# A change to a kernel

A Trainium2 kernel in raw Bass. Each change is traced through the code before it is run; then its result is given, and at the end why.

## The inputs

From the reference program:

~~~python
D_MODEL = 1024
BATCH = 1
SEQ = 512
DEPTH = 2
D_NSA = 512
D_LRU = 512
D_CONV = 512
D_MIX = D_NSA + D_LRU + D_CONV
HEAD_DIM = 64
N_HEADS = D_NSA // HEAD_DIM
N_KV = 2
N_REP = N_HEADS // N_KV
KV_W = N_KV * HEAD_DIM
L_CMP = 32
S_CMP = 16
CMP_HIDDEN = 256
L_SLC = 64
K_SEL = 16
WINDOW = 512
Q_BLOCK = 128
N_BRANCH = 3
ROPE_THETA = 10000.0
LRU_BLOCKS = 8
LRU_BLOCK_W = D_LRU // LRU_BLOCKS
LRU_CONV = 4
LRU_C = 8.0
CONV_K = 31
EPS = 1e-6
NEG = -1e30
FORCE = 1e4
COL_SIZES = (D_NSA, KV_W, KV_W, KV_W, KV_W, KV_W, KV_W, N_HEADS * N_BRANCH,
             D_NSA, D_LRU, D_LRU, D_CONV, D_CONV, D_CONV)
N_IN = D_NSA * 2 + KV_W * 6 + N_HEADS * N_BRANCH + D_LRU * 2 + D_CONV * 3
GRID_W = 64
MEM_LEN = 256
NEG_2 = -1e30
A_HEADS = 8
A_KV_HEADS = 2
B_HEADS = 8
B_KV_HEADS = 2
B_WINDOW = 128
C_HEADS = 8
C_Q_RANK = 256
C_KV_RANK = 128
C_NOPE = 64
C_ROPE = 32
C_V = 64
D_HEADS = 8
D_WIN_R = 8
D_WIN_C = 16
X_HEADS = 4
X_HEAD_DIM = 128
IN_AB = sum(AB_SIZES)
def setup_inputs(seed=0):
    out = dict(first_inputs(seed))
    for name, value in second_inputs(seed + 1).items():
        if name != "x":
            out[name + "_2"] = value
    return out
def setup_inputs(seed=0):
    import zlib
    import numpy as np
    out = dict(_drawn_inputs(seed))
    spreads = {}
    factors = {'norm_g': 3.485,
     'b_gate': 8.0,
     'cmp_pos': 8.0,
     'lru_b_a': 8.0,
     'lru_b_i': 8.0,
     'conv_dw_b': 3.587,
     'conv_ln_g': 6.511,
     'conv_ln_b': 7.163,
     'g_mix_2': 3.475,
     'g_qa_2': 8.0,
     'g_ka_2': 8.0,
     'sink_b_2': 64.0,
     'g_cq_2': 8.0,
     'g_ckv_2': 8.0,
     'rpb_d_2': 6.407,
     'g_xq_2': 7.287,
     'g_mem_2': 4.42}
    for name, (base, spread) in spreads.items():
        noise = np.random.default_rng([zlib.crc32(name.encode()), seed]).standard_normal(out[name].shape)
        drawn = base * np.exp(spread * noise) if base else spread * noise
        out[name] = __import__('jax').numpy.asarray(drawn.astype(out[name].dtype))
    for name, factor in factors.items():
        out[name] = (out[name] * factor).astype(out[name].dtype)
    return out
~~~

## The kernel

This version passes the check below. Parts that the changes do not touch are left out, as marked.

~~~python
from contextlib import ExitStack
import numpy as np
import concourse.bass as bass
from concourse import mybir
F32 = mybir.dt.float32
F32R = mybir.dt.float32r
I32 = mybir.dt.int32
ALU = mybir.AluOpType
ACT = mybir.ActivationFunctionType
AX = mybir.AxisListType
P = 128
T = 512
# ... lines 13 to 16 left out
HD = 64
# ... lines 18 to 22 left out
LRU_K = 4
# ... lines 24 to 32 left out
RAW_RING = 7
# ... lines 34 to 37 left out
LN_TILES = 44
NORM_LAG = 3
LOW_LAG = 2
E_RING = 6
# ... lines 42 to 49 stand in the diff
HEAD_KINDS = ("q", "z_nsa", "qn", "qr")
class Strip:
    def __init__(self, part, kind, idx, weight, layer, col, chunks, operand, width=P, cols=T, twice=False, stat=None):
        self.part, self.kind, self.idx, self.weight, self.layer = part, kind, idx, weight, layer
# ... lines 54 to 57 left out
        if kind in HEAD_KINDS:
# ... lines 59 to 65 left out
def plan():
    strips = []
    def add(*a, **k):
        strips.append(Strip(*a, **k))
    for l in range(LAYERS):
# ... lines 71 to 78 stand in the diff
                add(("B", l), "cmp1", tuple(i), "cmp_w1", (l, i[0]), P * i[1], 16, ("cmp", l, i[0]), cols=2 * N_CMP)
            elif kind == "d":
                add(("B", l), "cmp2", i[0], "cmp_w2", (l, i[0]), 0, 2, ("hid", l, i[0]), width=HD, cols=2 * N_CMP, twice=True)
            else:
                add(("B", l), kind, i[0], "w_in", l, COLS[kind] + P * i[0], DC, ("h1", l))
# ... lines 84 to 87 left out
    for l in range(LAYERS):
        if l == 0:
            for m in (1, 0):
                base = 768 * m
                add(("AB", 0), "kn" if m == 0 else "kr", 0, "w_in_ab_2", 0, base + 512, DC, ("h2", l))
                for c in range(4):
                    add(("AB", 0), "qn" if m == 0 else "qr", c, "w_in_ab_2", 0, base + P * c, DC, ("h2", l))
# ... lines 95 to 143 left out
for _l in range(LAYERS):
    PARAMS += [(("norm_g", _l), 8), (("b_gate", _l), 1), (("cmp_pos", _l), 64), (("lru_conv_w", _l), 16),
               (("lru_conv_b", _l), 4), (("lru_b_a", _l), 4), (("lru_b_i", _l), 4), (("dw_w", _l), 4 * CONV_K),
# ... lines 147 to 167 left out
def build(nc, stream, x_in, mem_in, pos_in, par_in, const_in, extra_in, lruw_in, bias_in, out, counts):
    STRIPS, PIECES, _ = plan()
    new = {}
    first_pass = counts is None
    with ExitStack() as ctx:
# ... lines 173 to 179 left out
        def mark(topic, key=None, by=1):
            seen = new.setdefault(topic, {})
            seen["#"] = seen.get("#", 0) + by
            assert key is None or key not in seen, (topic, key)
            if key is not None:
                seen[key] = seen["#"]
            return sem(topic), by
        def after(topic, key=None):
            if key is None:
                return sem(topic), new[topic]["#"]
            if first_pass:
                return sem(topic), 1
            return sem(topic), counts[topic][key]
# ... lines 193 to 207 left out
        ybuf = sb("ybuf", [P, 12, T])
# ... lines 209 to 212 left out
        sp8 = sb("sp8", [P, 8])
        small = sb("small", [P, 192])
# ... lines 215 to 219 left out
        TEMP = 11 * T
        temp = sb("temp", [P, TEMP])
        def tmp(i, n=T):
            return temp[:, i * T:i * T + n]
        bank = [ctx.enter_context(nc.psum_tensor(f"bank{i}", [P, T], F32)) for i in range(8)]
# ... lines 225 to 227 left out
        def PR(name, l=0, i=0, w=1):
            a, _ = PARAM_AT[(name, l)]
            return par[:, a + i:a + i + w]
# ... lines 231 to 254 left out
        def tiles(part):
# ... lines 256 to 259 left out
            if kind == "NSA":
                for j in range(4):
                    for i, br in [(None, 0)] + [(i, br) for i in range(NT) for br in (1, 2)]:
                        for r in range(2):
                            h = j + 4 * r
                            rows = slice(HD * r, HD * r + HD)
                            t = dict(scale=HD ** -0.5, sink=None, size=18, width=HD, y=ybuf[:, j, :], chunks=[j], r=r)
# ... lines 267 to 280 left out
            elif kind in ("A2", "B2", "C2", "D2"):
                half = part[1]
                heads = range(8) if kind in ("A2", "B2") else range(4)
                for j in range(len(heads) // 2):
                    for i in range(NT):
                        for r in range(2):
# ... lines 287 to 289 left out
                            ks, mask, sink, scale, yc = slice(0, T), None, None, HD ** -0.5, j
                            if kind in ("A2", "B2"):
# ... lines 292 to 294 left out
                                if kind == "B2":
# ... lines 296 to 299 left out
                                    sink = PR("sink", 0, h)
                                    yc = 4 + j
                            elif kind == "C2":
                                rows = slice(0, 96)
                                q = qk(side_hi, side_lo, h, rows, qs)
                                v, kchunk, scale, yc = h, 4 + h, 96 ** -0.5, 2 * half + j
# ... lines 306 to 312 left out
                            out.append(dict(q=q, k=k, nk=nk, mask=mask, scale=scale, sink=sink, gate=None, pv=pv, cmp=False, r=r,
                                            size=2, pos=r, width=HD, y=ybuf[:, yc, qs], chunks=[yc], qs=slice(0, P), start=True, stop=True))
            else:
                for pair in range(2):
                    for i in range(NT):
                        for r in range(2):
# ... lines 319 to 322 left out
                            out.append(dict(q=q, k=k, nk=MEM, mask=None, scale=P ** -0.5, sink=None, gate=None, cmp=False, r=r,
                                            pv=[vx[:, h, b, :] for b in range(MEM // P)], size=2, pos=r, width=P, start=True, stop=True,
                                            y=ybuf[:, 2 * pair:2 * pair + 2, qs], chunks=[2 * pair, 2 * pair + 1]))
# ... lines 326 to 331 left out
        vx = ybuf[:, 8:10, :].rearrange("p a b -> p (a b)").rearrange("p (h b d) -> p h b d", h=4, b=2)
        def extra(name):
            a = {"rotc": 0, "band": P, "colmask": P + 384}[name]
# ... lines 335 to 342 stand in the diff
        vraw = [tmp(4), tmp(5)]
        cmpf = temp[:, 6 * T:6 * T + 1024]
        hid = temp[:, 8 * T:8 * T + 124].rearrange("p (c n) -> p c n", c=2)
        vcr = temp[:, 8 * T + 124:8 * T + 186]
        kcr = temp[:, 8 * T + 186:8 * T + 248]
        gsb = temp[0:24, 9 * T:10 * T]
        hs, hm, vcb = [tmp(6), tmp(7)], tmp(5), tmp(9)
        krb = tmp(10)
        E = [tmp(i) for i in range(E_RING)]
        PT = [tmp(E_RING + i) for i in range(PT_RING)]
        gbuf = [tmp(0), tmp(1)]
        upb, actf = tmp(2), tmp(3)
        mstd = tmp(5, MEM)
        def col(i):
            return small[:, i:i + 1]
        def rope_units(s):
            if s.kind in ("q", "qn"):
                return [(C("rot"), s.idx)]
            if s.kind in ("k_s", "kn"):
# ... lines 362 to 364 left out
            if s.kind == "k_w":
                return [(C("rot"), 5)]
            if s.kind == "k_c":
# ... lines 368 to 380 left out
        for l in range(LAYERS):
            PROGRAM += [("norm", ("h1", l), "norm_g", l), ("strips", ("A", l)), ("strips", ("B", l)), ("end",),
# ... lines 383 to 386 left out
        for l in range(LAYERS):
# ... lines 388 to 390 left out
            else:
                PROGRAM += [("norm", ("h2", l), "g_mix", l)]
                for half in range(2):
                    PROGRAM += ([("bias", 1)] if half else []) + [("strips", ("DN", half)), ("end",), ("attend", ("D2", half))]
# ... lines 395 to 408 left out
        for l in range(LAYERS):
            FACTOR.update({("A", l): ("h1", l), ("AB", 0) if l == 0 else ("DN", 0): ("h2", l), ("XK", l): ("mem", l),
# ... lines 411 to 428 left out
        TURNS = [s.n for s in STRIPS if s.kind in ("v_s", "v_w", "v", "vd", "ukv", "xv")]
# ... lines 430 to 433 left out
        for step in PROGRAM:
            if step[0] == "attend":
                ts = tiles(step[1])
                family = {"NSA": ("mix", step[1][1]), "X2": ("mix3", step[1][1]), "AB2": ("mix2", 0)}.get(step[1][0], ("mix2", 1))
                for t in ts:
                    t["a"], t["g"] = at_tile, at_group
                    banks = SCORES if step[1][0] == "NSA" and at_tile - ts[0]["a"] < LN_TILES else SCORES + (0,)
                    t["bank"] = banks[(at_tile - ts[0]["a"]) % len(banks)]
                    t["held"] = held.get(t["bank"])
                    held[t["bank"]] = at_tile
                    t["first"], t["last"] = t["pos"] == 0, t["pos"] == t["size"] - 1
                    at_tile += 1
                    at_group += t["last"]
# ... lines 447 to 464 left out
        def XV(h):
            return temp[:, (6 * T + MEM * h):(6 * T + MEM * h + MEM)]
        def mixed(name, k):
            return ybuf[:, mixed_chunk(name, k), :]
# ... lines 469 to 504 left out
        LN_MEAN, LN_V, LN_R, LN_T = small[:, 76:80], small[:, 64:68], small[:, 68:72], small[:, 72:76]
        def sums_of(name):
# ... lines 507 to 513 left out
            return (buf, total, n, 4 * (m or f),
                    small[:, a:a + n], small[:, a + 4:a + 4 + n], small[:, a + 8:a + 8 + n])
        def turn_src(s):
            if s.kind == "v_s" or s.kind == "v" and s.idx == 0:
                return vraw[0], (0, 1)
            if s.kind == "v":
                return tmp(9), (2, 3)
            if s.kind == "v_w":
# ... lines 522 to 529 left out
        def HN(n):
            s = STRIPS[n]
            return raws[n % 4] if s.kind in ("qn", "kn") else LAT(s.kind, s.idx)
        def head_sums(n):
            k = STRIPS[n].kind
            w = 2 if k in ("qn", "kn") else 1
            a = 88 + 24 * (n % 2)
            return (w, {"cq": 256, "ckv": P}.get(k, HD)) + tuple(small[:, a + 8 * i:a + 8 * i + NT * w] for i in range(3))
        def first_strip(name):
            return next(s.n for s in STRIPS if s.operand == name)
        def ends_norm(s):
            return s.kind in ("qn", "kn", "ckv") or s.kind == "cq" and s.idx == 1
        def LAT(kind, c):
            return ybuf[:, c if kind == "cq" else 2, :]
        def NM(a):
            return col(16 + a % E_RING)
        def sums(t):
# ... lines 547 to 550 left out
            return small[:, at:at + w], small[:, at + SUMS:at + SUMS + w]
        def pair_sums(t):
            at, w = 136 + 8 * (t["a"] // 2 % 3), 8 if t["cmp"] else 2
            return small[:, at:at + w], small[:, at + SUMS:at + SUMS + w]
        def pair_rows(t):
            at = T * (t["a"] % E_RING)
            return temp[:, at:at + 2 * T].rearrange("p (r c) -> p r c", r=2)[:, :, 0:NT * CMP_PAD].rearrange("p r (b n) -> p r b n", b=NT)
# ... lines 558 to 563 left out
        def direct(s):
            if s.kind in ("qd", "xq"):
                c = s.idx
                return side_hi[:, c, :], side_lo[:, c, :]
            if s.kind == "kd":
                return side_hi[:, 4 + s.idx, :], side_lo[:, 4 + s.idx, :]
            c, a = 4 + s.idx // 2, MEM * (s.idx % 2)
# ... lines 571 to 577 stand in the diff
                    stage(n - 1 - i)
        def flush(rng, *after_strip):
            for n in range(rng[-1] + 1, rng[-1] + 1 + len(after_strip)):
                for i, stage in enumerate(after_strip):
                    if rng[0] <= n - 1 - i <= rng[-1]:
                        stage(n - 1 - i)
        block = ctx.enter_context(nc.Block())
        @block.sync
        def _(sp):
            sp.dma_start(par[:, :], par_in).then_inc(*mark("par_in", 0, 16))
            def load(p):
                q = PIECES[p]
                at, m, w = q.at, q.m, q.w
                if p >= RAW_RING:
                    last = p - RAW_RING
                    sp.wait_ge(*after("weights_used" if PIECES[last].whole else split_topic(last), last))
# ... lines 594 to 602 left out
            sp.dma_start(ybuf[:, 1, :].bitcast(I32), pos_in.partition_broadcast(P)).then_inc(*mark("pos_in", 0, 16))
            for p in range(STRIPS[2].pieces[0], len(PIECES)):
                load(p)
            for c in range(DC):
                sp.wait_ge(*after("y_out", c))
                sp.dma_start(out[P * c:P * c + P, :], ybuf[:, c, :]).then_inc(*mark("stored", c, 16))
            sp.wait_ge(*after("stored"))
        @block.tensor
        def _(pe):
# ... lines 612 to 663 left out
            def side(n):
# ... lines 665 to 667 left out
                if s.kind not in ("qn", "kn"):
# ... lines 669 to 675 left out
                        ins = pe.transpose(bank[4 + s.turn % 2][:, P * b:P * b + P], src[:, P * b:P * b + P], ident)
                    ins.then_inc(*mark("v_turned", s.turn))
                if s.kind == "cmp2" and s.idx == 1:
                    pe.wait_ge(*after("strip_taken", n))
# ... lines 680 to 694 stand in the diff
                    for i in range(NT):
                        ins = pe.transpose(bank[6][:, 24 * i:24 * i + 24], gsb[:, P * i:P * i + P], ident[0:24, 0:24])
                    ins.then_inc(*mark("gates_turned", l))
            def rotate(n):
                s = STRIPS[n]
                for u in s.units:
                    rot, _ = UNITS[u]
                    pe.wait_ge(*after("head_normed" if s.kind in ("qn", "kn") else "strip_taken", n))
# ... lines 703 to 707 left out
            def head_sum(n):
# ... lines 709 to 714 left out
                if s.kind in ("ckv", "qn"):
                    pe.wait_ge(*after("head_mean", n - 1))
                for i in range(NT):
                    for p in parts:
                        ins = pe.matmul(bank[2][:, w * i:w * i + w], hs[p % 2][:, P * i:P * i + P], ones, start=(p == parts[0]), stop=(p == n))
# ... lines 720 to 725 stand in the diff
                pe.wait_ge(*after("head_factor", n))
                if s.kind in ("ckv", "qn"):
                    pe.wait_ge(*after("head_used", n - 1))
# ... lines 729 to 733 left out
            def later(n):
                if STRIPS[n].kind in ("qn", "kn"):
                    rotate(n)
            def attend(part):
# ... lines 738 to 766 left out
                def value(t, b):
                    a, r = t["a"], t["r"]
                    out = bank[6 + t["g"] % 2]
                    last = b == len(t["pv"]) - 1
# ... lines 771 to 773 left out
                    else:
                        dst = out[HD * r:HD * r + HD, t["qs"]] if t["width"] == HD else out[:, P * r:P * r + P]
                        ins = pe.matmul(dst, t["pv"][b], PT[a % PT_RING][:, P * b:P * b + P], start=t["start"] and b == 0, stop=t["stop"] and last)
                    if last:
# ... lines 778 to 819 left out
            def pe_end(k):
                pe.drain().then_inc(*mark("part_ended_pe", ("P", k)))
                pe.wait_ge(*after("part_ended_act", ("A", k)))
                pe.wait_ge(*after("part_ended", ("D", k)))
            seen = set()
            for step in PROGRAM:
                kind = step[0]
                if kind == "strips":
                    rng = part_range(STRIPS, step[1])
                    name = FACTOR.get(step[1])
                    for n in rng:
                        between = {}
                        if name is not None and n == rng[0] + 1:
# ... lines 833 to 835 left out
                        stages(n, rng, side, late, later)
                    flush(rng, side, late, later)
# ... lines 838 to 845 left out
        def _(act):
# ... lines 847 to 859 left out
            def high(name, k, src, scale=1.0):
                act.activation(operand(name, k)[0], src, ACT.Copy, scale=scale).then_inc(*mark("operand_high", (name, k)))
# ... lines 862 to 866 left out
            def norm(name, g, l, last):
                if name in LAST_USE:
                    act.wait_ge(*after("weights_used", last_of(LAST_USE[name])))
                for c in range(DC):
                    if c == DC - 1 and last in DEFER:
                        evac(part_range(STRIPS, last)[-1])
# ... lines 873 to 878 left out
                    high(name, c, x_t[:, c, :], PR(g, l, c))
# ... lines 880 to 883 left out
            def factor_root(name):
# ... lines 885 to 888 left out
                act.activation(r, v, ACT.Sqrt).then_inc(*mark("norm_root", name))
# ... lines 890 to 893 left out
            def evac(n):
                s = STRIPS[n]
                k = s.kind
                if k in ("z_lru", "z_conv", "z_nsa"):
                    c = s.idx + {"z_nsa": 0, "z_lru": 4, "z_conv": 8}[k]
                    act.wait_ge(*after("strip_taken", n))
                    act.activation(ybuf[:, c, :], ybuf[:, c, :], ACT.Silu).then_inc(*mark("z_silu", n))
                elif k == "glu_b":
                    act.wait_ge(*after("strip_taken", n))
                    act.activation(gb, gb, ACT.Sigmoid).then_inc(*mark("glu_sig", n))
                elif k == "g":
                    act.wait_ge(*after("strip_taken", n))
                    act.activation(gsb, gsb, ACT.Sigmoid, bias=PR("b_gate", s.layer)[0:24, :]).then_inc(*mark("gates_sig", s.layer))
                elif k in ("qn", "kn", "cq", "ckv"):
                    act.wait_ge(*after("strip_taken", n))
                    if k == "ckv" or k == "qn" and s.idx >= 1:
                        act.wait_ge(*after("head_sum", n - 1 if k == "ckv" else n - 2))
                    act.activation(hs[n % 2], HN(n), ACT.Square).then_inc(*mark("head_squares", n))
                elif k == "cmp1":
                    kv, c = s.idx
                    act.wait_ge(*after("strip_taken", n))
                    act.activation(hid[:, c, :], hid[:, c, :], ACT.Silu).then_inc(*mark("cmp_silu", (s.layer, c)))
                elif k == "pw2":
                    act.wait_ge(*after("strip_taken", n))
                    high(("mix", s.layer), 8 + s.idx, mixed(("mix", s.layer), 8 + s.idx))
                elif k == "resid" and s.stat is not None:
                    act.wait_ge(*after("strip_taken", n))
                    if s.stat == ("h2", 0):
# ... lines 922 to 924 left out
                        act.activation(x, x, ACT.Copy, scale=PR("final_g", 0, s.idx)).then_inc(*mark("x_gained", s.idx))
                        act.wait_ge(*after("x_gained", s.idx))
                    square(s.stat, s.idx, x_t[:, s.idx, :])
                    if s.part[0] == "OUT2":
# ... lines 929 to 931 left out
                        high(("mem", l), c, mem_t[:, c, :], PR("g_mem", l, c))
                        square(("mem", l), c, mem_t[:, c, :])
                elif k == "cmp2" and s.idx == 0:
                    act.wait_ge(*after("strip_taken", n))
                    act.activation(kc_hi[:, :, 0:N_CMP], kcr.rearrange("p (g n) -> p g n", g=2), ACT.Copy
                                   ).then_inc(*mark("kc_high", s.layer[0]))
# ... lines 938 to 952 left out
            def side(n):
                s = STRIPS[n]
                if ends_norm(s):
                    _, _, v, r, _ = head_sums(n)
                    act.wait_ge(*after("head_mean", n))
# ... lines 958 to 972 stand in the diff
                    dst = UNITS[u][1]
                    if isinstance(dst, int):
                        rows = 96 if s.kind == "uq" else P
# ... lines 976 to 983 stand in the diff
                    for c in range(2 if s.kind == "cq" else 1):
                        act.wait_ge(*after("lat_in", (s.kind, c)))
# ... lines 986 to 993 stand in the diff
                    a = t["a"]
                    if t["cmp"]:
                        if t["r"] == 1:
                            act.wait_ge(*after("cmp_shifted", a))
                            e = pair_rows(t | {"a": a - 1})
                            act.activation(e, e, ACT.Exp, scale=t["scale"]).then_inc(*mark("exps", a))
# ... lines 1000 to 1004 left out
                    act.activation(e, e, ACT.Exp, bias=m, scale=-1.0, accum_out=total).then_inc(*mark("exps", a))
                    if t["sink"] is not None:
                        act.activation(sinks, t["sink"], ACT.Exp, bias=m).then_inc(*mark("sinks", a))
# ... lines 1008 to 1023 left out
            def extra_stage(kind, l, c=None):
                if kind == "split":
                    split(l, c)
                elif kind == "ln_factor":
                    act.wait_ge(*after("ln_mean_square", l))
                    act.activation(LN_R, LN_V, ACT.Sqrt).then_inc(*mark("ln_root", l))
                elif kind == "ln_silu":
                    act.wait_ge(*after("ln_scaled", (l, c)))
                    act.activation(acc[:, c, :], acc[:, c, :], ACT.Silu, scale=PR("ln_g", l, c), bias=PR("ln_b", l, c)
# ... lines 1033 to 1043 left out
            def sines():
                act.wait_ge(*after("angles", 0))
                act.activation(sin_t[:, :], ybuf[:, 2, :], ACT.Sin).then_inc(*mark("sines", 0))
                act.activation(cos_t[:, :], ybuf[:, 3, :], ACT.Sin).then_inc(*mark("sines", 1))
            def act_end(k):
                act.drain().then_inc(*mark("part_ended_act", ("A", k)))
# ... lines 1050 to 1052 left out
            for at, step in enumerate(PROGRAM):
                kind = step[0]
                if kind == "tables":
                    act.wait_ge(*after("lam_abs", 0))
                    act.activation(small[:, 8:16], small[:, 0:8], ACT.Exp, scale=-1.0).then_inc(*mark("lam_exp", 0))
                    split_to(last_of(0))
                elif kind == "norm":
                    l = step[3]
                    if step[1][0] == "h1":
                        act.dma_start(lruw, lruw_in[l].rearrange("c p m -> p c m")).then_inc(*mark("lruw_in", l, 16))
# ... lines 1063 to 1073 left out
                elif kind == "bias":
# ... lines 1075 to 1079 left out
                elif kind == "strips":
                    rng = part_range(STRIPS, step[1])
                    most = last_of(rng[-1]) if step[1] in BEFORE_ATTENTION else len(PIECES)
                    for n in rng:
                        split_to(min(last_of(n + 1), most))
                        if n == rng[0] and step[1] in FACTOR:
# ... lines 1086 to 1090 left out
                        if step[1] in DEFER and n == rng[-1]:
# ... lines 1092 to 1094 left out
                        stages(n, rng, side, late, later)
                        if step[1] == ("A", 0) and n == rng[0] + 6:
                            sines()
                    else:
                        flush(rng, side, late, later)
# ... lines 1100 to 1110 left out
        def _(dve):
            state = {"split": 0}
            def settle(ins):
                ins.then_inc(*mark("dve_step"))
                dve.wait_ge(*after("dve_step"))
# ... lines 1116 to 1141 left out
            def norm(name, g, l, last):
                for c in range(DC):
                    low(name, c, x_t[:, c, :], PR(g, l, c))
# ... lines 1145 to 1148 left out
                if last in DEFER:
                    for n in part_range(STRIPS, last)[-2:]:
                        side(n)
# ... lines 1152 to 1178 left out
            def evac(n):
# ... lines 1180 to 1183 left out
                if k in ("z_lru", "z_conv", "z_nsa"):
                    c = s.idx + {"z_nsa": 0, "z_lru": 4, "z_conv": 8}[k]
                    scaled(n, ybuf[:, c, :]).then_inc(*mark("strip_taken", n))
                elif k == "u_lru":
                    l, c = s.layer, s.idx
# ... lines 1189 to 1197 stand in the diff
                elif k == "glu_b":
                    scaled(n, gb).then_inc(*mark("strip_taken", n))
                elif k == "glu_a":
                    l, c = s.layer, s.idx
# ... lines 1202 to 1205 left out
                    dve.tensor_tensor(u, u, gb, ALU.mult).then_inc(*mark("glu", (l, c)))
                    dve.wait_ge(*after("glu", (l, c)))
                elif k in ("q", "k_s", "k_w", "k_c", "qr", "kr", "krope"):
# ... lines 1209 to 1212 left out
                elif k in ("v_s", "v_w", "v", "vd"):
                    scaled(n, turn_src(s)[0]).then_inc(*mark("strip_taken", n))
                elif k == "v_c":
# ... lines 1216 to 1218 left out
                elif k in ("qn", "kn", "cq", "ckv"):
# ... lines 1220 to 1222 left out
                elif k == "cmp2":
                    l = s.layer[0]
                    if s.idx == 0:
                        dve.tensor_copy(kcr, src[:, 0:62]).then_inc(*mark("strip_taken", n))
                        dve.wait_ge(*after("kc_high", l))
                        z = small[:, 48:50]
# ... lines 1229 to 1235 left out
                elif k == "pw2":
                    c = 8 + s.idx
                    dve.tensor_tensor(ybuf[:, c, :], src[:, :], ybuf[:, c, :], ALU.mult).then_inc(*mark("strip_taken", n))
# ... lines 1239 to 1275 left out
            def head_norm(n):
                s = STRIPS[n]
                dve.wait_ge(*after("head_spread", n))
                if s.kind in ("qn", "kn"):
                    g, v = PR("g_qa" if s.kind == "qn" else "g_ka"), HN(n)
                    dve.scalar_tensor_tensor(out=v, in0=v, scalar=g, in1=bank[6][:, :], op0=ALU.mult, op1=ALU.mult).then_inc(*mark("head_normed", n))
                    dve.wait_ge(*after("head_normed", n))
                else:
                    for c in range(2 if s.kind == "cq" else 1):
                        g = PR("g_cq", 0, c) if s.kind == "cq" else PR("g_ckv")
# ... lines 1286 to 1291 left out
            def side(n):
# ... lines 1293 to 1295 left out
                if s.kind not in ("qn", "kn"):
                    rope(n)
                if s.kind == "cmp1" and s.idx == (0, 1):
                    cmp_blocks(s.layer[0], 1)
                if s.kind == "pw2":
                    low(("mix", s.layer), 8 + s.idx, mixed(("mix", s.layer), 8 + s.idx))
                if s.kind == "resid" and s.stat == ("h2", 0):
                    add_squares(("first", 0), s.idx)
                if s.kind == "resid" and s.stat is not None:
                    add_squares(s.stat, s.idx)
                    if s.part[0] == "OUT2":
                        name = ("mem", s.part[1])
                        low(name, s.idx, mem_t[:, s.idx, :], PR("g_mem", s.part[1], s.idx))
# ... lines 1309 to 1326 left out
                if s.kind == "cmp2" and s.idx == 1:
                    dve.wait_ge(*after("vc_turned", s.layer[0]))
# ... lines 1329 to 1331 left out
                if s.kind == "g":
                    l = s.layer
# ... lines 1334 to 1337 left out
            def rope(n):
                s = STRIPS[n]
                for u in s.units:
# ... lines 1341 to 1344 left out
                    table = {"qn": "2d", "kn": "2d", "qr": "1d", "kr": "1d", "krope": "c"}.get(s.kind)
# ... lines 1346 to 1351 left out
                    to = rr if dst != "krope" else krb
                    dve.tensor_tensor(to[0:rows, :], src[0:rows, :], cos[0:rows, :], ALU.mult).then_inc(*mark("rope_taken", u))
                    dve.wait_ge(*after("rope_taken", u))
                    dve.tensor_tensor(to[0:rows, :], to[0:rows, :], rt[0:rows, :], ALU.add).then_inc(*mark("roped", u))
# ... lines 1356 to 1359 left out
                    elif dst == "cmp":
                        cmp_blocks(s.layer, 0)
            def later(n):
                if STRIPS[n].kind in ("qn", "kn"):
# ... lines 1364 to 1384 stand in the diff
                pos = PR("cmp_pos", l, 32 * kv, 32).rearrange("p (a k) -> p a k", a=2)
                dst = cmpf[:, 0:992].rearrange("p (k g n) -> p k g n", k=16, g=2)
                for g in range(2):
# ... lines 1388 to 1395 left out
            def attend(part):
                ts, between = ATT[part], extras(part)
                def maxed(t):
# ... lines 1399 to 1413 left out
                    if t["mask"] is not None:
                        ins = dve.tensor_tensor_reduce(e, x, t["mask"], -t["scale"], 3.0e38, ALU.add, ALU.min, MX(a))
                    else:
                        ins = dve.tensor_scalar(e, x, -t["scale"], None, ALU.mult, ALU.min, accum_out=MX(a))
# ... lines 1418 to 1458 left out
                for i in range(len(ts) + OUT_LAG + 1):
# ... lines 1460 to 1465 left out
                    if OUT_LAG <= i < len(ts) + OUT_LAG and ts[i - OUT_LAG]["last"]:
# ... lines 1467 to 1496 left out
            def dve_end(k):
                dve.drain().then_inc(*mark("part_ended", ("D", k)))
                dve.wait_ge(*after("part_ended_pe", ("P", k)))
                dve.wait_ge(*after("part_ended_act", ("A", k)))
            def taps(part, i):
                if part[0] in TAPS:
                    before = 0 if part[0] == "A" else sum(TAPS["A"])
                    a = before + sum(TAPS[part[0]][:i])
                    b = a + TAPS[part[0]][i]
# ... lines 1506 to 1508 left out
                for t in range(a, b):
                    c, j = t // CONV_K, t % CONV_K
                    w = PR("dw_w", l, CONV_K * c + j)
# ... lines 1512 to 1516 left out
                    elif j == 0:
                        settle(dve.tensor_scalar(run, u_conv[:, c, 0:T], w, PR("dw_b", l, c), ALU.mult, ALU.add))
# ... lines 1519 to 1521 left out
            def tables():
                dve.wait_ge(*after("const_in", 0))
                dve.wait_ge(*after("pos_in", 0))
                ang, k, r, rc = (ybuf[:, i, :] for i in range(4))
# ... lines 1526 to 1542 left out
            def decay():
                dve.wait_ge(*after("par_in", 0))
                lam = PR("lru_lam", 0, 0, 8)
                a, e, nl, s, s2, p = (small[:, 8 * i:8 * i + 8] for i in range(6))
# ... lines 1547 to 1557 left out
            for at, step in enumerate(PROGRAM):
                kind = step[0]
                if kind == "tables":
                    decay()
                    split_to(last_of(0))
                elif kind == "norm":
                    l = step[3]
                    norm(step[1], step[2], l, PROGRAM[at - 1][1] if PROGRAM[at - 1][0] == "strips" else None)
                    if step[1][0] == "h1":
                        dve.memset(u_lru[:, 0:LRU_K - 1], 0.0).then_inc(*mark("dve_step"))
# ... lines 1568 to 1570 left out
                elif kind == "bias":
                    dve.drain().then_inc(*mark("bias_free", step[1]))
                elif kind == "strips":
                    rng = part_range(STRIPS, step[1])
                    most = last_of(rng[-1]) if step[1] in BEFORE_ATTENTION else len(PIECES)
                    for n in rng:
                        split_to(min(last_of(n + 1), most))
                        if n == rng[0] and step[1] in FACTOR:
                            factor(FACTOR[step[1]])
                            split_to(last_of(n + 2))
                            dve.wait_ge(*after("factor_in", FACTOR[step[1]]))
                        evac(n)
# ... lines 1583 to 1589 stand in the diff
                        if step[1] == ("AB", 0) and 1 <= n - rng[0] < 5:
                            dve.wait_ge(*after("first_spread", 0))
# ... lines 1592 to 1598 stand in the diff
                    for k in step[2]:
                        low(step[1], k, mixed(step[1], k))
                elif kind == "end":
                    dve_end(step[1])
                elif kind == "final":
                    factor(("final", 0))
                    dve.wait_ge(*after("factor_in", ("final", 0)))
                    for c in range(DC):
                        dve.scalar_tensor_tensor(out=ybuf[:, c, :], in0=x_t[:, c, :], scalar=PR("g_final", 0, c), in1=rstd[:, :],
                                                 op0=ALU.mult, op1=ALU.mult).then_inc(*mark("y_out", c))
        @block.gpsimd
        def _(pool):
            def settle(ins):
                ins.then_inc(*mark("pool_step"))
                pool.wait_ge(*after("pool_step"))
            def decay():
                nl, s, s2, p = (small[:, 8 * i:8 * i + 8] for i in range(2, 6))
                pool.wait_ge(*after("series_in", 0))
                for d in (15, 13, 11, 9, 7, 5, 3, 1):
                    settle(pool.tensor_tensor(p, p, s2, ALU.mult))
                    settle(pool.tensor_scalar(p, p, 1.0, 1.0 / d, ALU.mult, ALU.add))
# ... lines 1620 to 1626 stand in the diff
                pool.tensor_tensor(s[0], acc[:, 0, :], acc[:, 1, :], ALU.add).then_inc(*mark("ln_pool"))
                pool.tensor_tensor(s[1], acc[:, 2, :], acc[:, 3, :], ALU.add).then_inc(*mark("ln_pool"))
                pool.wait_ge(*after("ln_pool"))
                pool.tensor_tensor(s[0], s[0], s[1], ALU.add).then_inc(*mark("ln_added", l))
# ... lines 1631 to 1637 left out
            ends = {part_range(STRIPS, ("B", l))[-1]: l for l in range(LAYERS)}
            for p, q in enumerate(PIECES):
# ... lines 1640 to 1644 left out
                if p == last_of(1):
                    decay()
# ... lines 1647 to 1684 left out
def pack_weights(a):
# ... lines 1686 to 1691 left out
    for s in strips:
        if isinstance(s.weight, tuple):
            name, half = s.weight
            w = a[name][s.layer][FH * P * half:FH * P * (half + 1)]
        else:
            w = a[s.weight][s.layer]
# ... lines 1698 to 1706 left out
def pack_params(a):
# ... lines 1708 to 1713 left out
    for l in range(LAYERS):
        for name, src in (("norm_g", "norm_g"), ("lru_conv_b", "lru_conv_b"), ("lru_b_a", "lru_b_a"), ("lru_b_i", "lru_b_i"),
# ... lines 1716 to 1721 left out
        put("lru_conv_w", l, a["lru_conv_w"][l].reshape(LRU_K, 4, P).transpose(2, 1, 0).reshape(P, -1))
# ... lines 1723 to 1750 left out
def kernel(**inputs):
# ... lines 1752 to 1755 left out
    arrays = dict(
        weights=pack_weights(a), x=np.ascontiguousarray(a["x"][0].T), mem=np.ascontiguousarray(a["mem_2"][0].T),
        positions=np.ascontiguousarray(a["positions"][0]), params=pack_params(a), consts=consts, extra=extra,
        lru_w=pack_lru(a), bias=pack_bias(a),
# ... lines 1760 to 1769 left out
~~~

## The check

Each version is built for the chip and then run in the instruction-level simulator with its race detector on. The run must end, and the outputs must be finite and agree with the reference within bounds. A version can fail by a data race, a semaphore race, a deadlock, NaN or inf, wrong values, a read of memory that it has not written, or a refusal by the build. The simulator fills memory that was never written with NaN and refuses most reads of bytes that still belong to an earlier tile.

## Change 1, to the kernel above

~~~diff
--- before.py
+++ after.py
@@ -42,8 +42,8 @@
 PT_RING = 4
 SCORES = (1, 2, 3)
 SUMS = 24
-TAPS = {"A": [0, 0, 0, 0, 3] + 3 * [6, 1, 6, 1, 3],
-        "B": [5, 0, 5, 1, 5, 1, 1, 0, 4, 1, 5, 1, 5, 1, 5, 2, 5, 5, 6, 6, 6]}
+TAPS = {"A": [0, 0, 0, 4, 5] + 3 * [1, 2, 6, 6, 4],
+        "B": [1, 0, 4, 3, 0, 5, 0, 0, 0, 2, 0, 6, 2, 6, 0, 2, 4, 5, 6, 6, 6]}
 COLS = dict(zip(
     ("q", "k_c", "v_c", "k_s", "v_s", "k_w", "v_w", "g", "z_nsa", "u_lru", "z_lru", "glu_a", "glu_b", "z_conv"),
     np.cumsum([0, 512, 128, 128, 128, 128, 128, 128, 24, 512, 512, 512, 512, 512]).tolist()))
@@ -71,8 +71,8 @@
         for c in range(4):
             for kind in ("z_lru", "u_lru", "glu_b", "glu_a", "z_conv"):
                 add(("A", l), kind, c, "w_in", l, COLS[kind] + P * c, DC, ("h1", l))
-        b = [("k_c", 0), ("v_c", 0), ("q", 0), ("c", 0, 0), ("q", 1), ("c", 0, 1), ("q", 2), ("d", 0), ("q", 3), ("c", 1, 0),
-             ("k_s", 0), ("c", 1, 1), ("v_s", 0), ("d", 1), ("k_w", 0), ("g", 0), ("v_w", 0),
+        b = [("k_c", 0), ("v_c", 0), ("q", 0), ("q", 1), ("c", 0, 0), ("q", 2), ("c", 0, 1), ("q", 3), ("d", 0), ("k_s", 0),
+             ("c", 1, 0), ("v_s", 0), ("c", 1, 1), ("k_w", 0), ("d", 1), ("g", 0), ("v_w", 0),
              ("z_nsa", 0), ("z_nsa", 1), ("z_nsa", 2), ("z_nsa", 3)]
         for kind, *i in b:
             if kind == "c":
@@ -335,8 +335,9 @@
             return extra_sb[:, a:a + EXTRA_AT[name][1]]
         sq, sq_sum = [acc[:, 0, :], acc[:, 1, :]], acc[:, 2, :]
         mem_sq, mem_sq_sum = [tmp(0, MEM), tmp(1, MEM)], tmp(2, MEM)
-        u_lru, xc, lr, li, la, gb = tmp(0, T + 3), temp[:, T + 8:2 * T + 8], temp[:, 2 * T + 8:3 * T + 8], \
-            temp[:, 3 * T + 8:4 * T + 8], temp[:, 4 * T + 8:5 * T + 8], temp[:, 5 * T + 8:6 * T + 8]
+        u_lru, xc, la2, li, la = tmp(0, T + 3), temp[:, T + 8:2 * T + 8], temp[:, 2 * T + 8:3 * T + 8], \
+            temp[:, 3 * T + 8:4 * T + 8], temp[:, 4 * T + 8:5 * T + 8]
+        xrun, gate_r, gate_i, gb = bank[3][:, :], bank[4][:, :], bank[5][:, :], bank[6][:, :]
         lruw = temp[:, 6 * T + 8:6 * T + 8 + 8 * P].rearrange("p (c m) -> p c m", c=8)
         raws, raw = [tmp(0), tmp(1), tmp(5), tmp(8)], [tmp(0), tmp(1)]
         rt, rr = tmp(2), tmp(3)
@@ -571,7 +572,7 @@
             return side_hi[:, c, a:a + MEM], side_lo[:, c, a:a + MEM]
         def cmp_strip(l, kv, c):
             return next(s.n for s in STRIPS if s.part == ("B", l) and s.kind == "cmp1" and s.idx == (kv, c))
-        sp8n = small[:, 56:64]
+        sp8n, sp16n = small[:, 56:64], small[:, 184:192]
         def stages(n, rng, *after_strip):
             for i, stage in enumerate(after_strip):
                 if n - 1 - i >= rng[0]:
@@ -680,15 +681,6 @@
                     for g in range(2):
                         ins = pe.transpose(bank[6][0:N_CMP, HD * g:HD * g + HD], vcr[0:HD, N_CMP * g:N_CMP * g + N_CMP], ident[0:HD, 0:HD])
                     ins.then_inc(*mark("vc_turned", s.layer[0]))
-                if s.kind == "u_lru":
-                    l, c = s.layer, s.idx
-                    pe.wait_ge(*after("lru_conv", (l, c)))
-                    if c == 0:
-                        pe.wait_ge(*after("lruw_in", l))
-                    else:
-                        pe.wait_ge(*after("lru_gates", (l, c - 1)))
-                    pe.matmul(bank[4][:, :], lruw[:, c, :], xc, start=True, stop=True)
-                    pe.matmul(bank[5][:, :], lruw[:, 4 + c, :], xc, start=True, stop=True).then_inc(*mark("lru_mm", (l, c)))
                 if s.kind == "g":
                     l = s.layer
                     pe.wait_ge(*after("gates_sig", l))
@@ -720,6 +712,15 @@
                 ins.then_inc(*mark("head_sum", n))
             def late(n):
                 s = STRIPS[n]
+                if s.kind == "u_lru":
+                    l, c = s.layer, s.idx
+                    pe.wait_ge(*after("lru_conv", (l, c)))
+                    if c == 0:
+                        pe.wait_ge(*after("lruw_in", l))
+                    else:
+                        pe.wait_ge(*after("lru_out", (l, c - 1)))
+                    pe.matmul(gate_r, lruw[:, c, :], xc, start=True, stop=True)
+                    pe.matmul(gate_i, lruw[:, 4 + c, :], xc, start=True, stop=True).then_inc(*mark("lru_mm", (l, c)))
                 if not ends_norm(s):
                     return
                 w, _, _, r, _ = head_sums(n)
@@ -958,15 +959,6 @@
                     act.activation(r, v, ACT.Sqrt).then_inc(*mark("head_root", n))
                 if s.kind not in ("qn", "kn"):
                     roped(n)
-                if s.kind == "u_lru":
-                    l, c = s.layer, s.idx
-                    act.wait_ge(*after("lru_mm", (l, c)))
-                    act.activation(lr, bank[4][:, :], ACT.Sigmoid, bias=PR("lru_b_a", l, c)).then_inc(*mark("lru_r", (l, c)))
-                    act.activation(li, bank[5][:, :], ACT.Sigmoid, bias=PR("lru_b_i", l, c)).then_inc(*mark("lru_gates", (l, c)))
-                    act.wait_ge(*after("lru_r", (l, c)))
-                    act.wait_ge(*after("decay", 0))
-                    act.activation(la, lr, ACT.Exp, scale=sp8n[:, 4 * l + c:4 * l + c + 1]).then_inc(*mark("lru_a", (l, c)))
-                    act.activation(lr, lr, ACT.Tanh, scale=sp8[:, 4 * l + c:4 * l + c + 1]).then_inc(*mark("lru_th", (l, c)))
             def roped(n):
                 s = STRIPS[n]
                 for u in s.units:
@@ -976,8 +968,13 @@
                         act.wait_ge(*after("roped", u))
                         act.activation(side_hi[0:rows, dst, :], rr[0:rows, :], ACT.Copy).then_inc(*mark("roped_high", u))
             def later(n):
-                if STRIPS[n].kind in ("qn", "kn"):
+                s = STRIPS[n]
+                if s.kind in ("qn", "kn"):
                     roped(n)
+                if s.kind == "u_lru":
+                    l, c = s.layer, s.idx
+                    act.wait_ge(*after("lru_b2", (l, c)))
+                    act.activation(gate_r, gate_r, ACT.Sqrt).then_inc(*mark("lru_root", (l, c)))
             def late(n):
                 s = STRIPS[n]
                 if ends_norm(s) and s.kind in ("cq", "ckv"):
@@ -986,8 +983,16 @@
                         high((s.kind,), c, LAT(s.kind, c))
                 if s.kind == "u_lru":
                     l, c = s.layer, s.idx
-                    act.wait_ge(*after("lru_b2", (l, c)))
-                    act.activation(lr, lr, ACT.Sqrt).then_inc(*mark("lru_root", (l, c)))
+                    k = 4 * l + c
+                    act.wait_ge(*after("lru_mm", (l, c)))
+                    act.activation(gate_r, gate_r, ACT.Sigmoid, bias=PR("lru_b_a", l, c)).then_inc(*mark("lru_r", (l, c)))
+                    act.activation(gate_i, gate_i, ACT.Sigmoid, bias=PR("lru_b_i", l, c)).then_inc(*mark("lru_i", (l, c)))
+                    act.wait_ge(*after("lru_r", (l, c)))
+                    act.wait_ge(*after("decay", 0))
+                    act.activation(la, gate_r, ACT.Exp, scale=sp8n[:, k:k + 1])
+                    act.activation(la2, gate_r, ACT.Exp, scale=sp16n[:, k:k + 1]).then_inc(*mark("lru_a", (l, c)))
+                    act.wait_ge(*after("lru_a", (l, c)))
+                    act.activation(gate_r, gate_r, ACT.Tanh, scale=sp8[:, k:k + 1]).then_inc(*mark("lru_th", (l, c)))
             def attend(part):
                 ts, between = ATT[part], extras(part)
                 def exps(t):
@@ -1189,9 +1194,10 @@
                     scaled(n, u_lru[:, LRU_K - 1:]).then_inc(*mark("strip_taken", n))
                     dve.wait_ge(*after("strip_taken", n))
                     w = lambda j: PR("lru_conv_w", l, 4 * c + j)
-                    settle(dve.tensor_scalar(xc, u_lru[:, 0:T], w(0), PR("lru_conv_b", l, c), ALU.mult, ALU.add))
+                    settle(dve.tensor_scalar(xrun, u_lru[:, 0:T], w(0), PR("lru_conv_b", l, c), ALU.mult, ALU.add))
                     for j in range(1, LRU_K):
-                        ins = dve.scalar_tensor_tensor(out=xc, in0=u_lru[:, j:j + T], scalar=w(j), in1=xc, op0=ALU.mult, op1=ALU.add)
+                        to = xc if j == LRU_K - 1 else xrun
+                        ins = dve.scalar_tensor_tensor(out=to, in0=u_lru[:, j:j + T], scalar=w(j), in1=xrun, op0=ALU.mult, op1=ALU.add)
                         if j < LRU_K - 1:
                             settle(ins)
                     ins.then_inc(*mark("lru_conv", (l, c)))
@@ -1364,21 +1370,24 @@
                     rope(n)
                 if STRIPS[n].kind == "u_lru":
                     l, c = STRIPS[n].layer, STRIPS[n].idx
+                    dve.wait_ge(*after("lru_th", (l, c)))
+                    dve.tensor_tensor(li, gate_i, xc, ALU.mult)
+                    dve.scalar_tensor_tensor(out=gate_r, in0=la2, scalar=1.0, in1=gate_r, op0=ALU.add, op1=ALU.mult
+                                             ).then_inc(*mark("lru_b2", (l, c)))
+            def last(n):
+                s = STRIPS[n]
+                if s.kind == "u_lru":
+                    l, c = s.layer, s.idx
                     dve.wait_ge(*after("lru_root", (l, c)))
-                    settle(dve.tensor_tensor(lr, lr, li, ALU.mult))
-                    settle(dve.tensor_tensor_scan(xc, la, lr, 0.0, ALU.mult, ALU.add))
+                    settle(dve.tensor_tensor(gate_r, gate_r, li, ALU.mult))
+                    settle(dve.tensor_tensor_scan(gate_i, la, gate_r, 0.0, ALU.mult, ALU.add))
                     dve.wait_ge(*after("z_silu", n - 1))
-                    settle(dve.tensor_tensor(ybuf[:, 4 + c, :], xc, ybuf[:, 4 + c, :], ALU.mult))
+                    dve.tensor_tensor(ybuf[:, 4 + c, :], gate_i, ybuf[:, 4 + c, :], ALU.mult).then_inc(*mark("lru_out", (l, c)))
+                    dve.wait_ge(*after("lru_out", (l, c)))
             def late(n):
                 s = STRIPS[n]
                 if ends_norm(s):
                     head_norm(n)
-                if s.kind == "u_lru":
-                    l, c = s.layer, s.idx
-                    dve.wait_ge(*after("lru_th", (l, c)))
-                    settle(dve.tensor_tensor(li, li, xc, ALU.mult))
-                    settle(dve.tensor_tensor(xc, la, la, ALU.mult))
-                    dve.scalar_tensor_tensor(out=lr, in0=xc, scalar=1.0, in1=lr, op0=ALU.add, op1=ALU.mult).then_inc(*mark("lru_b2", (l, c)))
             def cmp_blocks(l, kv):
                 if kv == 1:
                     dve.wait_ge(*after("weights_used", last_of(cmp_strip(l, 0, 1))))
@@ -1583,7 +1592,7 @@
                         if step[1] in DEFER and n == rng[-1]:
                             break
                         split_to(min(last_of(n + 2), last_of(n) + SPLIT_RING, most))
-                        stages(n, rng, side, late, later)
+                        stages(n, rng, side, late, later, last)
                         if step[1] == ("A", 0) and n == rng[0] + 6:
                             tables()
                         taps(step[1], n - rng[0])
@@ -1592,7 +1601,7 @@
                             for c in (2 * (n - rng[0]) - 2, 2 * (n - rng[0]) - 1):
                                 settle(dve.tensor_tensor(x_t[:, c, :], x_t[:, c, :], bank[5][:, :], ALU.mult))
                     else:
-                        flush(rng, side, late, later)
+                        flush(rng, side, late, later, last)
                 elif kind == "attend":
                     attend(step[1])
                 elif kind == "split":
@@ -1620,7 +1629,8 @@
                 settle(pool.tensor_tensor(p, p, s, ALU.mult))
                 settle(pool.tensor_scalar(p, p, 16.0, 0.0, ALU.mult, ALU.add))
                 settle(pool.tensor_tensor(sp8[:, :], p, nl, ALU.add))
-                pool.tensor_scalar(sp8n, sp8[:, :], -1.0, 0.0, ALU.mult, ALU.add).then_inc(*mark("decay", 0))
+                settle(pool.tensor_scalar(sp8n, sp8[:, :], -1.0, 0.0, ALU.mult, ALU.add))
+                pool.tensor_scalar(sp16n, sp8[:, :], -2.0, 0.0, ALU.mult, ALU.add).then_inc(*mark("decay", 0))
             def layer_norm(l):
                 pool.wait_ge(*after("conv_taps", l))
                 s = [u_conv[:, c, PAD:] for c in range(4)]
~~~

### Trace

1. Inventory.
- TAPS: new tap counts for "A" and "B".
- Part B order: the q, cmp1, cmp2, `k_s` and `v_s` strips are permuted, and `k_w` moves before `d 1`.
- Buffers: `lr` goes and `la2` takes its temp columns. `xrun`, `gate_r`, `gate_i` and `gb` become banks 3, 4, 5 and 6.
- `sp16n` is small[:,184:192].
- PE: the lru matmuls move from side to late and wait on `lru_out` instead of `lru_gates`.
- ACT: gates, exps and tanh move to late; Sqrt moves to later.
- DVE: the convolution accumulates in `xrun`; the product into `li` and the `lru_b2` operation go to later; the scan, with the products before and after it, goes to a new stage `last`, which is passed to stages and flush.
- Pool: one extra settle and the `sp16n` write before `decay`.

2. TAPS sums. New A is 9 + 3·19 = 66. New B is 1+0+4+3+0+5+0+0+0+2+0+6+2+6+0+2+4+5+6+6+6 = 58. The total is 124 = 4·31, as before (54 + 70). In A, glu_a sits at indices 3, 8, 13 and 18. The running counts are 4 at step 3, 31 at step 11, 37 at step 12 (chunk 1 ready since 8), 62 at step 18 and 66 at step 19. Every chunk exists before its first tap. The B list has 21 entries, matching B's 21 counts. Where `run` lives is left out.

3. Can the four-stage LRU pipeline deadlock? For `u_lru` at index u, evac is at u, late at u+2, later at u+3, last at u+4.
- PE late waits `lru_conv`, set by DVE at u, and `lru_out` of c-1, set by DVE at (u-5)+4 = u-1.
- ACT late at u+2 waits `lru_mm`.
- DVE later at u+3 waits `lru_th`. ACT later at u+3 waits `lru_b2`. DVE last at u+4 waits `lru_root`.

Every wait points backwards. For c=3, u=16, and last falls at n=20, inside `flush(rng, side, late, later, last)`. No cycle appears.

4. Are buffers overwritten early? The next convolution writes `xc` at u+5, after DVE read it at u+3. PE had finished with it, since `lru_mm` precedes `lru_th`. `la` and `la2` of c+1 are written after `lru_mm` of c+1, which follows `lru_out` of c, incremented after the scan. The two Exps read `gate_r`, and Tanh overwrites it only after `after("lru_a", (l, c))`; the Activation queue is strict FIFO. `li` has no increment of its own, but the following instruction carries `lru_b2`, and DVE reads `li` only after ACT answered with `lru_root`. `lru_i` has no waiter, yet it precedes `lru_th` in that FIFO. Ordered.

5. Are the operands legal? The Trainium skill's PSUM page allows one PSUM tensor input per VectorE instruction. `tensor_tensor(li, gate_i, xc)` has one. The `lru_b2` operation takes `la2` from SBUF and `gate_r` from PSUM. `gate_r, gate_r, li`, the scan over `la` and `gate_r`, `gate_i` times ybuf, `u` times `gb`, and `u_lru` with `xrun` also have one each. All PSUM outputs are four-byte. Pool touches none of these banks.

6. Does `sp16n` collide? `pair_sums` tops out at 136 + 16 + 24 + 8 = 184, exclusive. `head_sums` tops out at 88 + 24 + 16 + 8 = 136. Columns 184 to 191 lie in the 192-column tensor and outside both. ACT waits `decay`, now on the last Pool write, with a settle before it. The body of `sums` is left out.

7. Do banks 3 and 6 meet another user in part A? The strip bank choice is left out; the printed uses of bank 6 belong to part B and head strips. DVE finishes all of part A's flush before its evac of B's first strip, and B's rotations wait on `strip_taken`. No conflict is shown there.

8. Now part B's order. New indices: k_c 0, v_c 1, q0 2, q1 3, c00 4, q2 5, c01 6, q3 7, d0 8, k_s 9, c10 10, v_s 11, c11 12, k_w 13, d1 14, g 15, v_w 16, z_nsa 17 to 20. `cmp_blocks(l, 0)` runs in the side of k_c at step 1, before c00 at 4. `cmp_blocks(l, 1)` runs in the side of c01 at step 7, before c10 at 10. Each d follows both of its c strips. Producers precede consumers.

9. What did the gap between `d 1` and `g` protect? Both PE side stages write bank 6:
- d1: `pe.transpose(bank[6][0:N_CMP, ...], vcr...)`, then increment `vc_turned`.
- g: `pe.wait_ge(*after("gates_sig", l))`, then `pe.transpose(bank[6][:, 24 * i:24 * i + 24], gsb...)`.

DVE's side of d1 waits `vc_turned` and consumes that result; its copy lines 1329 to 1331 are left out, but the transposed values exist only in bank 6. Before the change, d1 was 13, k_w 14 and g 15. DVE did side(13) at step 14 and evac(15) at step 15, so `strip_taken` of g, then `gates_sig`, came after the bank 6 read. That chain ordered the pair.

10. The same chain with the new numbers. DVE step 15 runs `evac(n)` for g first, incrementing `strip_taken` of 15, and only then `stages`, whose side(14) waits `vc_turned` and reads bank 6. ACT step 15 waits `strip_taken` of 15, does the Sigmoid and increments `gates_sig`. PE step 15 does side(14) and increments `vc_turned`; PE step 16 runs strip 16, then side(15), which waits only for `gates_sig`. Nothing on that path follows the DVE read.

11. Could strip 16's own waits supply the order? Its weights are covered by ACT's `split_to(min(last_of(n + 1), most))` at step 15 at the latest, ahead of evac, and by Pool, not by DVE. The bank-free wait is not printed, but even `strip_taken` of 15 precedes side(14) on DVE; `strip_taken` of 16 cannot precede strip 16. The kernel listing shows the g branch whole: no wait sits between `l = s.layer`, `gates_sig` and the transposes. side(15) has no rotation whose wait could help. The gap stays open.

12. Do the accesses overlap? The vc transposes fill partitions 0 to 30, columns 0 to 127. The gate transposes fill all 128 partitions, columns 0 to 95. Same bank, same quadrant, shared bytes: PE may overwrite values, or collide, while DVE reads them. The PSUM page calls simultaneous access by two engines to one bank and quadrant an error.

13. Weighing. The LRU pipeline holds up on the printed waits, with left-out strip and tap banks as residual doubt. The fault is met in layer 0, part B: the read of `vc` in bank 6 against the gate transposes, since `strip_taken` of g now comes before that read. Missing ordering exists on every run, whatever the timing, so the race detector should report it before wrong values matter. The forecast is a data race.

Verdict before the run: it fails with a data race (chance of passing: 12 in 100).

### Result

The version failed with a data race.

~~~text
PsumBankConflict: PSUM bank conflict (core 0): PE WRITE(bank6) and the earlier DVE READ(bank6) both use PSUM bank 6, partitions 0-31, and nothing orders them: the earlier instruction is DVE instruction #267 and engine PE is only synchronized with DVE instructions through #263.
Prior Instruction I-20049 : DVE TensorCopy out=[dt.float32@vcz_set+49536:[[512, 31], [1, 128]]] in=[dt.float32@bank6_set:[[512, 31], [1, 128]]]  update:S[s_dve_step]++1
Current Instruction I-2446 :  PE Matmult wait:S[s_gates_sig]>=1 out=[dt.float32@bank6_set:[[512, 128], [1, 24]]] in=[dt.float32@consts_set:[[1154, 24], [1, 24]], dt.float32@temp_set+4608:[[5632, 24], [1, 128]]] start_tensor_calc=True stop_tensor_calc=True is_transpose=True tile_size=(32, 128) tile_position=(0, 0) 
~~~

## Trying a fix

Steps 9 to 12 found it. The DVE TensorCopy from bank6, 31 partitions by 128, is instruction #267; the gate transpose, 128 partitions by 24, waits only for s_gates_sig>=1, and PE has seen DVE only through #263. Waiting for the next strip's evacuation closes this without changing the new order.

~~~diff
--- before.py
+++ after.py
@@ -685,4 +685,5 @@
                     l = s.layer
                     pe.wait_ge(*after("gates_sig", l))
+                    pe.wait_ge(*after("strip_taken", n + 1))
                     for i in range(NT):
                         ins = pe.transpose(bank[6][:, 24 * i:24 * i + 24], gsb[:, P * i:P * i + P], ident[0:24, 0:24])
~~~

DVE takes strip 16 only after its side(14) has copied bank 6 and settled, so `strip_taken` of n + 1 orders that read before the gate transposes. PE has already issued strip 16 when side(15) waits, and DVE asks for `gates_turned` only later. A deadlock would need the split of strip 17 to depend on strip 17 itself, which is unlikely. The remaining risk is a second fault in left-out lines, such as columns 184 to 191 in `sums`. Chance of passing: 83 in 100.

The patched version passed the check.

The check confirms that the patch removes the conflict and brings no deadlock. The patched version was not run on a chip. It cures the fault by real order and keeps the new strip list. It gives up some overlap: the gate transposes, and the PE work behind them, now wait for DVE to take `v_w`, more than the bank 6 read itself needs. That DVE asks for `gates_turned` later, and what the split of a strip waits for, rested on left-out lines.

## Why change 1 failed

Two engines that use one PSUM bank and quadrant need an order between them, reads included; the Trainium skill's PSUM page gives the rule. Before the change `k_w` stood between the two strips, so DVE finished the side of d 1 before it took g, and `gates_sig` carried the order. By that page a chip is exposed too, to a collision error, wrong reads or overwritten `vc`. How often the timing would meet is not run.

The trace in hindsight. The forecast of a data race was right. Steps 9 to 11 decided it and hold: they compared the old and new distance between d 1 and g, placed g's evac ahead of the bank 6 read, and found no order in strip 16's own waits.

One sentence of step 7 is false: it says that the printed uses of bank 6 belong to part B and head strips. The printed `value` in `attend` also writes bank 6 or 7, by `out = bank[6 + t["g"] % 2]`. The slip did not touch the verdict, which rests on d 1 and g.

Steps 2, 6, 7, 9 and 11 touched left-out lines: `run`, `sums`, strip banks, the `vc` copy and strip 16's bank wait. The message settles the copy, and shows that strip 16's bank wait gave no order. The patched version keeps the LRU pipeline and `sp16n`, so the doubts in steps 6 and 7 produced no fault under this check.

To carry over. When strips are reordered in a software pipeline, list the PSUM banks that each strip's stages use. For strips sharing a bank and quadrant, check that the second write, or an earlier instruction of its engine, waits for an increment ordered after the first result's read, counting that the next strip's evac runs before the previous strip's side.
